# A change to a kernel

A Trainium2 kernel in Tile for eight cores. Each change is traced through the code before it is run; then its result is given, and at the end why.

## The inputs

From the reference program:

~~~python
D_MODEL = 2048
BATCH = 1
SEQ = 256
DEPTH = 1
MLSTM_HEADS = 4
MLSTM_QK_DIM = 256
MLSTM_V_DIM = 512
MLSTM_QK_WIDTH = MLSTM_HEADS * MLSTM_QK_DIM
MLSTM_WIDTH = MLSTM_HEADS * MLSTM_V_DIM
CHUNK = 64
N_GATE_COLS = 4 * MLSTM_HEADS
LRU_WIDTH = D_MODEL
LRU_BLOCKS = 16
LRU_BLOCK_DIM = LRU_WIDTH // LRU_BLOCKS
LRU_C = 8.0
CONV_W = 4
CONV_LEFT = 2
N_DIR = 2
NORM_EPS = 1e-6
N_IN = 2 * MLSTM_QK_WIDTH + 3 * MLSTM_WIDTH + N_GATE_COLS + 2 * LRU_WIDTH + 2 * D_MODEL
kernel_name = "hybrid_mlstm_rglru_gated_parallel_encoder"
_drawn_inputs = setup_float32
def setup_float32(seed: int = 0) -> dict:
    key = jax.random.key(0)
    ks = jax.random.split(key, 16)
    f32 = jnp.float32
    nrm = lambda k, shape, scale: jax.random.normal(k, shape, f32) * scale
    x = jax.random.normal(ks[0], (BATCH, SEQ, D_MODEL), f32)
    norm_g = 1.0 + nrm(ks[1], (DEPTH, D_MODEL), 0.02)
    w_in = nrm(ks[2], (DEPTH, D_MODEL, N_IN), D_MODEL ** -0.5)
    i_bias = nrm(ks[3], (DEPTH, 2 * MLSTM_HEADS), 0.1)
    f_bias = 3.0 + 3.0 * jax.random.uniform(ks[4], (DEPTH, 2 * MLSTM_HEADS), f32)
    b_if = jnp.concatenate([i_bias, f_bias], axis=-1)
    head_g = 1.0 + nrm(ks[5], (DEPTH, MLSTM_WIDTH), 0.02)
    conv_w = nrm(ks[6], (DEPTH, CONV_W, LRU_WIDTH), CONV_W ** -0.5)
    conv_b = nrm(ks[7], (DEPTH, LRU_WIDTH), 0.02)
    w_rg = nrm(ks[8], (DEPTH, N_DIR, 2, LRU_BLOCKS, LRU_BLOCK_DIM, LRU_BLOCK_DIM), LRU_BLOCK_DIM ** -0.5)
    b_rg = nrm(ks[9], (DEPTH, N_DIR, 2, LRU_WIDTH), 0.02)
    u = jax.random.uniform(ks[10], (DEPTH, N_DIR, LRU_WIDTH), f32, 0.9, 0.999)
    lru_lambda = jnp.log(u) - jnp.log1p(-u)
    w_branch_a = nrm(ks[11], (DEPTH, MLSTM_WIDTH, D_MODEL), MLSTM_WIDTH ** -0.5)
    w_branch_b = nrm(ks[12], (DEPTH, LRU_WIDTH, D_MODEL), LRU_WIDTH ** -0.5)
    w_out = nrm(ks[13], (DEPTH, D_MODEL, D_MODEL), D_MODEL ** -0.5)
    final_g = 1.0 + nrm(ks[14], (D_MODEL,), 0.02)
    return {"x": x, "norm_g": norm_g, "w_in": w_in, "b_if": b_if, "head_g": head_g,
            "conv_w": conv_w, "conv_b": conv_b, "w_rg": w_rg, "b_rg": b_rg,
            "lru_lambda": lru_lambda, "w_branch_a": w_branch_a, "w_branch_b": w_branch_b,
            "w_out": w_out, "final_g": final_g}
def setup_float32(seed=0):
    import zlib
    import numpy as np
    out = dict(_drawn_inputs(seed))
    spreads = {}
    factors = {'norm_g': 4.261, 'head_g': 8.0, 'b_rg': 8.0, 'final_g': 2.783}
    for name, (base, spread) in spreads.items():
        noise = np.random.default_rng([zlib.crc32(name.encode()), seed]).standard_normal(out[name].shape)
        drawn = base * np.exp(spread * noise) if base else spread * noise
        out[name] = __import__('jax').numpy.asarray(drawn.astype(out[name].dtype))
    for name, factor in factors.items():
        out[name] = (out[name] * factor).astype(out[name].dtype)
    return out
def setup_inputs():
    return {k: jnp.asarray(v).astype(jnp.bfloat16) for k, v in setup_float32(0).items()}
~~~

## The kernel

This version passes the check below.

~~~python
import concourse.bass as bass
from concourse import mybir
from concourse.kernels.custom_comms.operand import DstId, remote_transfer
from concourse.libnrt import (
    PhysicalAddress,
    get_dma_mask_from_physical,
    logical_to_physical_core_id,
)
GROUPS = [list(range(8))]
RANK = ("core_a", "core_b", "hbm")
BF = mybir.dt.bfloat16
F32 = mybir.dt.float32
F32R = mybir.dt.float32r
ALU = mybir.AluOpType
ACT = mybir.ActivationFunctionType
P = 128
EPS = 1e-6
NEG = -1e30
DEPTH = 3
def input_shard_spec():
    return {
        "head_g": (None, RANK),
        "conv_w": (None, None, RANK),
        "conv_b": (None, RANK),
        "w_rg": (None, None, None, RANK, None, None),
        "b_rg": (None, None, None, RANK),
        "lru_lambda": (None, None, RANK),
        "w_branch_a": (None, None, RANK),
        "w_branch_b": (None, None, RANK),
        "w_out": (None, None, RANK),
        "final_g": (RANK,),
    }
def _phys(arm):
    return [
        logical_to_physical_core_id(q, arm.node_id_4 & 1, trn_type="TRN2")
        for q in range(128)
    ]
def _to(arm, rank, mask, sem, src, dst):
    lg = arm.logical % 128
    pd = _phys(arm)[lg - lg % 8 + rank]
    reach = get_dma_mask_from_physical(arm.pa.phys, pd)
    mask = mask & reach
    assert mask, (lg, rank)
    pa = PhysicalAddress.from_phys(pd)
    return remote_transfer(
        dst_ids=[DstId(rid=pa.rid, pnc=pa.pnc)],
        dma_engine_mask=mask,
        remote_sem=sem.sem,
        src=src,
        dst=dst,
    )
def _engines_to0(arm):
    ph = _phys(arm)
    base = arm.logical % 128 - arm.logical % 8
    return sum(bin(get_dma_mask_from_physical(ph[base + q], ph[base])).count("1") for q in range(8))
def kernel(tc, ins, outs):
    nc = tc.nc
    out = outs[0]
    POOL = mybir.EngineType.Pool
    with (
        tc.sbuf_pool(name="sb", bufs=1) as sb,
        tc.sbuf_pool(name="wp", bufs=1) as wp,
        tc.psum_pool(name="pj", bufs=3) as pj,
        tc.psum_pool(name="tp", bufs=2) as tp,
        tc.psum_pool(name="ms", bufs=3) as ms,
    ):
        def T(shape, dt, name):
            return sb.tile(shape, dt, name=name)
        qk = T([P, 2, 2, 256], F32R, "qk")
        ssr = T([P, 2], F32, "ssr")
        Ya = T([P, 8, 512], BF, "Ya")
        Yb = T([P, 8, 512], BF, "Yb")
        Mg = [T([P, 8, 2, P], BF, "Mg0"), T([P, 8, P], BF, "Mg1"), T([P, 8, P], BF, "Mg2")]
        Rt = [T([P, 8, 256], BF, f"Rt{t}") for t in range(2)]
        Rs = [T([P, 8, t + 1], F32, f"Rs{t}") for t in range(2)]
        for t in range(2):
            nc.vector.memset(Rt[t][:], 0.0)
            nc.vector.memset(Rs[t][:], 0.0)
        with tc.collective(
            replica_groups=GROUPS,
            shared_outs=[t[:] for t in [qk, ssr, Ya, Yb] + Mg + Rt + Rs],
            sems=11,
        ) as cc, tc.manual_schedule():
            _body(tc, nc, ins, out, cc, T, wp, pj, tp, ms, qk, ssr, Ya, Yb, Mg, Rt, Rs, POOL)
def _body(tc, nc, ins, out, cc, T, wp, pj, tp, ms, qk, ssr, Ya, Yb, Mg, Rt, Rs, POOL):
    early = tc.sbuf_pool(name="early", bufs=1)
    eb = early.__enter__()
    def E(shape, dt, name):
        return eb.tile(shape, dt, name=name)
    V, S, G, PE = nc.vector, nc.scalar, nc.gpsimd, nc.tensor
    AX = mybir.AxisListType
    sems = cc.sems
    x = ins["x"][0].rearrange("(t p) d -> p t d", p=P)
    win = ins["w_in"][0].rearrange("(k p) n -> p k n", p=P)
    xt = E([P, 2, 2048], BF, "xt")
    def xload(c):
        nc.sync.dma_start(out=xt[:, :, c * 512:(c + 1) * 512], in_=x[:, :, c * 512:(c + 1) * 512])
    for c in range(4):
        xload(c)
    pid = nc.sync.partition_id()
    wt_ = E([P, P], BF, "wt_")
    V.memset(wt_[:], 1.0)
    pidv = nc.vector.partition_id()
    pidg = nc.gpsimd.partition_id()
    wps = pj.tile([P, P], F32, name="p")
    def warmup(n):
        for _ in range(n):
            PE.matmul(wps[:], lhsT=wt_[:], rhs=wt_[:], start=True, stop=True)
    ng = E([16, P], BF, "ng")
    vr = T([24, P], BF, "vr")
    r2 = lambda ap: ap.rearrange("(b p) -> b p", p=P)
    nc.scalar.dma_start(out=ng[:], in_=ins["norm_g"][0].rearrange("(k p) -> k p", p=P))
    nc.scalar.dma_start(out=vr[20:24], in_=ins["lru_lambda"][0].rearrange("d (b p) -> (d b) p", p=P))
    nc.scalar.dma_start(out=vr[2:10], in_=ins["conv_w"][0].rearrange("t (b p) -> (t b) p", p=P))
    loads = []
    def load(dst, src, after=None):
        i = nc.sync.dma_start(out=dst, in_=src)
        for dep in ([loads[-DEPTH if len(loads) > 5 else -DEPTH - 1]] if len(loads) >= DEPTH + 1 else []) + ([after] if after else []):
            tc.add_manual_dep(
                i.ins, dep.ins.name,
                mybir.DependencyInfo(mybir.DependencyClass.Sync, mybir.DependencyReason.DATA),
                reason="bounded number of loads in flight, behind exchanges that are due")
        loads.append(i)
        return i
    wsl = [wp.tile([P, 16, 256], BF, name=f"w{i}") for i in range(6)]
    def whalf(slot, view, h, after=None):
        load(wsl[slot][:, h * 8:h * 8 + 8], view[:, h * 8:h * 8 + 8], after)
    def wload(slot, view, after=None):
        whalf(slot, view, 0, after)
        whalf(slot, view, 1)
        return wsl[slot]
    def cols(base):
        return win[:, :, bass.ds(pid * 256 + base, 256)]
    def rows(name):
        return ins[name][0].rearrange("(k p) n -> p k n", p=P)
    wxb = wsl[1]
    for q in range(4):
        load(wxb[:, q * 4:q * 4 + 4], cols(8208)[:, q * 4:q * 4 + 4])
    wv = wload(0, cols(2048))
    wqk = wload(2, win[:, :, bass.ds((pid % 2) * 1024 + (pid // 2) * 256, 256)])
    wg = T([P, 16, 16], BF, "wg")
    load(wg[:], win[:, :, 8192:8208])
    wrg = T([P, 2, 2, 2, P], BF, "wrg")
    for d in range(2):
        load(wrg[:, d], ins["w_rg"][0, d].rearrange("g b c e -> c g b e"))
    wzb = wload(3, cols(10256))
    wo = wload(4, cols(4096))
    idb = T([P, P], BF, "idb")
    idf = T([P, P], F32, "idf")
    zf = T([P, P], F32, "zf")
    ones_b = T([P, P], BF, "ones_b")
    up = T([P, P], BF, "up")
    lo = T([P, P], BF, "lo")
    mkF = T([P, 256], F32, "mkF")
    mkB = T([P, 256], F32, "mkB")
    quart = T([P, 1], F32, "quart")
    mhalf = T([P, 2], F32, "mhalf")
    warm = T([P, 1], F32, "warm")
    G.memset(ones_b[:], 1.0)
    G.memset(quart[:], 0.25 + 2.0 ** -25)
    G.memset(mhalf[:], -0.5)
    S.activation(warm[:], quart[:], ACT.Softplus)
    G.affine_select(out=idb[:], in_=ones_b[:], pattern=[[-1, P]], compare_op=ALU.is_equal,
                    fill=0.0, base=0, channel_multiplier=1)
    G.dma_start(out=vr[10:12], in_=r2(ins["conv_b"][0]))
    G.dma_start(out=vr[12:20], in_=ins["b_rg"][0].rearrange("d g (b p) -> (d g b) p", p=P))
    G.dma_start(out=vr[0:2], in_=r2(ins["head_g"][0]))
    bif = T([P, 16], BF, "bif")
    G.dma_start(out=bif[:], in_=ins["b_if"][0].partition_broadcast(P))
    fg = T([P, 256], BF, "fg")
    G.dma_start(out=fg[:], in_=ins["final_g"][:].partition_broadcast(P))
    G.tensor_copy(idf[:], idb[:])
    id2 = T([P, P], BF, "id2")
    G.tensor_tensor(out=id2[:], in0=idb[:], in1=idb[:], op=ALU.add)
    G.affine_select(out=up[:], in_=ones_b[:], pattern=[[1, P]], compare_op=ALU.is_ge,
                    fill=0.0, base=0, channel_multiplier=-1)
    G.affine_select(out=lo[:], in_=ones_b[:], pattern=[[-1, P]], compare_op=ALU.is_ge,
                    fill=0.0, base=0, channel_multiplier=1)
    xpad = T([P, 2, 260], F32, "xpad")
    G.memset(xpad[:], 0.0)
    warmup(20)
    gp = ms.tile([P, 64], BF, name="m")
    PE.transpose(gp[:, 0:16], ng[:], idb[:16, :16])
    gcol = T([P, 16], F32, "gcol")
    V.tensor_copy(gcol[:], gp[:, 0:16])
    hT = T([P, 16, 256], BF, "hT")
    hR = E([P, 16, 256], F32R, "hR")
    sq = T([P, 2, 2], F32, "sq")
    junk = [E([P, 1024], BF, f"junk{i}") for i in range(2)]
    pts = [tp.tile([P, 4, 256], BF, name="t") if i < 2 else ms.tile([P, 4, 256], BF, name="m") for i in range(4)]
    def transposes(k4):
        for kk in range(4):
            c = (k4 * 4 + kk) * P
            for t in range(2):
                PE.transpose(pts[k4][:, kk, t * P:(t + 1) * P], xt[:, t, c:c + P], idb[:])
    def evacs(dst, k4, k0=0, k1=4):
        for kk in range(k0, k1):
            k = k4 * 4 + kk
            if k4 % 2:
                S.activation(dst[:, k, :], pts[k4][:, kk, :], ACT.Copy, scale=gcol[:, k:k + 1])
            else:
                V.tensor_scalar(dst[:, k, :], pts[k4][:, kk, :], gcol[:, k:k + 1], None, op0=ALU.mult)
    def sumsq_s(t, h):
        S.activation(junk[0][:], xt[:, t, h * 1024:(h + 1) * 1024], ACT.Square, accum_out=sq[:, h, t:t + 1])
    def sumsq_v(t, h):
        xv = xt[:, t, h * 1024:(h + 1) * 1024]
        V.scalar_tensor_tensor(out=junk[1][:], in0=xv, scalar=1.0, in1=xv,
                               op0=ALU.mult, op1=ALU.mult, accum_out=sq[:, h, t:t + 1])
    pxb = [pj.tile([P, 256], F32, name="p") for _ in range(2)]
    def xbmm(k0, k1):
        for c in range(2):
            for k in range(k0, k1):
                PE.matmul(pxb[c][:], lhsT=wxb[:, k, c * P:(c + 1) * P], rhs=hT[:, k, :],
                          start=(k == 0), stop=(k == 15))
    for k4 in range(4):
        transposes(k4)
    warmup(8)
    evacs(hT, 0)
    evacs(hT, 1)
    sumsq_v(1, 0)
    evacs(hT, 2)
    evacs(hT, 3)
    sumsq_s(0, 0)
    for q in range(4):
        xbmm(q * 4, q * 4 + 4)
        if q == 2:
            PE.transpose(gp[:, 32:56], vr[:], idb[:24, :24])
    sumsq_v(1, 1)
    sumsq_v(0, 1)
    rst = T([P, 2], F32, "rst")
    V.tensor_tensor(out=rst[:], in0=sq[:, 0], in1=sq[:, 1], op=ALU.add)
    V.tensor_scalar(rst[:], rst[:], 1.0 / 2048, EPS, op0=ALU.mult, op1=ALU.add)
    vec = T([P, 24], F32, "vec")
    V.tensor_copy(vec[:], gp[:, 32:56])
    lam = vec[:, 20:24]
    brh = T([P, 8], F32, "brh")
    V.tensor_scalar(brh[:], vec[:, 12:20], 0.5, None, op0=ALU.mult)
    hg4 = T([P, 2], F32, "hg4")
    V.tensor_scalar(hg4[:], vec[:, 0:2], 0.25, None, op0=ALU.mult)
    le = T([P, 4], F32, "le")
    S.activation(le[:], lam, ACT.Softplus, scale=-1.0)
    rstd = T([P, 2], F32, "rstd")
    G.tensor_tensor(out=rstd[:], in0=rst[:], in1=mhalf[:], op=ALU.pow)
    G.memset(zf[:], 0.0)
    G.memset(mkF[:], 0.0)
    G.memset(mkB[:], 0.0)
    G.affine_select(out=mkF[:, P:], in_=zf[:], pattern=[[-1, P]], compare_op=ALU.is_ge,
                    fill=NEG, base=0, channel_multiplier=1)
    G.affine_select(out=mkB[:, :P], in_=zf[:], pattern=[[1, P]], compare_op=ALU.is_ge,
                    fill=NEG, base=0, channel_multiplier=-1)
    class Proj:
        def __init__(self, w, rhs=hT):
            self.ps = pj.tile([P, 2, 256], F32, name="p")
            self.w, self.rhs = w, rhs
        def mm(self, c, k0=0, k1=16):
            for k in range(k0, k1):
                PE.matmul(self.ps[:, c, :], lhsT=self.w[:, k, c * P:(c + 1) * P], rhs=self.rhs[:, k, :],
                          start=(k == 0), stop=(k == 15))
    rp = ms.tile([P, 256], F32, name="m")
    for t in range(2):
        PE.transpose(rp[:, t * P:(t + 1) * P], rstd[:, t:t + 1].to_broadcast([P, P]), idf[:])
    evacs(hR, 1)
    evacs(hR, 3)
    rrow = T([P, 256], F32, "rrow")
    V.tensor_copy(rrow[:], rp[:])
    rrow2 = rrow[:].unsqueeze(1).to_broadcast([P, 2, 256])
    for b in range(2):
        V.tensor_tensor(out=xpad[:, b, 2:258], in0=pxb[b][:], in1=rrow[:], op=ALU.mult)
    vg = [pj.tile([P, 256], F32, name="p") for _ in range(2)]
    for kh in range(2):
        for t in range(2):
            for k in range(kh * 8, kh * 8 + 8):
                PE.matmul(vg[t][:], lhsT=hT[:, k, t * P:(t + 1) * P], rhs=wv[:, k, :],
                          start=(k == 0), stop=(k == 15))
    xc = T([P, 2, 256], BF, "xc")
    acc = [T([P, 2, 256], F32, f"acc{i}") for i in range(2)]
    cw = lambda t, b: vec[:, 2 + 2 * t + b:3 + 2 * t + b]
    for b in range(2):
        S.activation(acc[0][:, b], xpad[:, b, 0:256], ACT.Identity, scale=cw(0, b),
                     bias=vec[:, 10 + b:11 + b])
    evacs(hR, 0)
    evacs(hR, 2)
    hc = T([P, 4], F32, "hc")
    V.tensor_scalar(hc[:], le[:], -4.0, None, op0=ALU.mult)
    for b in range(2):
        V.scalar_tensor_tensor(out=acc[1][:, b], in0=xpad[:, b, 1:257], scalar=cw(1, b),
                               in1=acc[0][:, b], op0=ALU.mult, op1=ALU.add)
    for b in range(2):
        V.scalar_tensor_tensor(out=acc[0][:, b], in0=xpad[:, b, 2:258], scalar=cw(2, b),
                               in1=acc[1][:, b], op0=ALU.mult, op1=ALU.add)
    for b in range(2):
        V.scalar_tensor_tensor(out=xc[:, b], in0=xpad[:, b, 3:259], scalar=cw(3, b),
                               in1=acc[0][:, b], op0=ALU.mult, op1=ALU.add)
    xo = T([P, 2, 256], BF, "xo")
    G.tensor_copy(xo[:], xt[:, :, bass.ds(pidg * 256, 256)])
    wR = E([P, 16, 256], F32R, "wR")
    G.tensor_copy(wR[:, 0:4, :], wqk[:, 0:4, :])
    S.copy(wR[:, 4:8, :], wqk[:, 4:8, :])
    G.tensor_copy(wR[:, 8:12, :], wqk[:, 8:12, :])
    S.copy(wR[:, 12:16, :], wqk[:, 12:16, :])
    vb = [T([P, 256], BF, f"vb{t}") for t in range(2)]
    for t in range(2):
        S.activation(vb[t][:], vg[t][:, 0:256], ACT.Copy, scale=rstd[:, t:t + 1])
    pqk = Proj(wR, hR)
    pqk.mm(0)
    pg = ms.tile([P, 2, 16], F32, name="m")
    for t in range(2):
        for k in range(16):
            PE.matmul(pg[:, t, :], lhsT=hT[:, k, t * P:(t + 1) * P], rhs=wg[:, k, :],
                      start=(k == 0), stop=(k == 15))
    gt = T([P, 2, 4], F32, "gt")
    hsel = bass.ds(pidv // 2, 4, step=4)
    gr = [T([P, 16], F32, f"gr{t}") for t in range(2)]
    for t in range(2):
        V.scalar_tensor_tensor(out=gr[t][:], in0=pg[:, t, :], scalar=rstd[:, t:t + 1], in1=bif[:],
                               op0=ALU.mult, op1=ALU.add)
    for t in range(2):
        V.tensor_copy(gt[:, t, :], gr[t][:, hsel])
    ig, fgt = gt[:, :, 0:2], gt[:, :, 2:4]
    fe = T([P, 2, 2], F32, "fe")
    S.activation(fe[:], fgt, ACT.Softplus, scale=-1.0)
    lfs = T([P, 3, 2, 2], BF, "lfs")
    lr = T([P, 2, 2], F32, "lr")
    V.tensor_copy(lfs[:, 0], fe[:])
    V.tensor_tensor(out=lr[:], in0=fe[:], in1=lfs[:, 0], op=ALU.subtract)
    V.tensor_copy(lfs[:, 1], lr[:])
    V.tensor_tensor(out=lfs[:, 2], in0=lr[:], in1=lfs[:, 1], op=ALU.subtract)
    th = T([P, 2, 2, 512], F32, "th")
    a = T([P, 2, 512], F32, "a")
    def gates(g):
        for d in range(2):
            gp2 = ms.tile([P, 2, 256], F32, name="m")
            for b in range(2):
                PE.matmul(gp2[:, b, :], lhsT=wrg[:, d, g, b, :], rhs=xc[:, b, :], start=True, stop=True)
            for b in range(2):
                S.activation(th[:, d, g, b * 256:(b + 1) * 256], gp2[:, b, :], ACT.Tanh,
                             scale=0.5, bias=brh[:, d * 4 + g * 2 + b:d * 4 + g * 2 + b + 1])
    gates(0)
    for d in range(2):
        for b in range(2):
            sl = slice(b * 256, (b + 1) * 256)
            h_ = hc[:, d * 2 + b:d * 2 + b + 1]
            S.activation(a[:, d, sl], th[:, d, 0, sl], ACT.Exp, scale=h_, bias=h_)
    pqk.mm(1)
    bp = ms.tile([P, 2, 2, 3], F32, name="m")
    part = lambda t, d: lfs[:, :, t, d]
    PE.matmul(bp[:, 0, 0, :], lhsT=up[:], rhs=part(0, 0), start=True, stop=True)
    PE.matmul(bp[:, 1, 0, :], lhsT=up[:], rhs=part(1, 0), start=True, stop=False)
    PE.matmul(bp[:, 1, 0, :], lhsT=ones_b[:], rhs=part(0, 0), start=False, stop=True)
    PE.matmul(bp[:, 1, 1, :], lhsT=lo[:], rhs=part(1, 1), start=True, stop=True)
    PE.matmul(bp[:, 0, 1, :], lhsT=lo[:], rhs=part(0, 1), start=True, stop=False)
    PE.matmul(bp[:, 0, 1, :], lhsT=ones_b[:], rhs=part(1, 1), start=False, stop=True)
    bc = T([P, 2, 2], F32, "bc")
    V.tensor_reduce(out=bc[:], in_=bp[:], axis=AX.X, op=ALU.add)
    ac = T([P, 2, 2], F32, "ac")
    V.tensor_tensor(out=ac[:], in0=ig, in1=bc[:], op=ALU.add)
    mqk = T([P, 2, 256], F32R, "mqk")
    imqk = V.tensor_tensor(out=mqk[:], in0=pqk.ps[:], in1=rrow2, op=ALU.mult)
    early.__exit__(None, None, None)
    late = tc.sbuf_pool(name="late", bufs=1)
    lb = late.__enter__()
    def L(shape, dt, name):
        return lb.tile(shape, dt, name=name)
    for arm in tc.SwitchCoreId([POOL], n=256):
        r = arm.logical % 8
        cc.remote_dma_fused([
            _to(arm, r, 0x00FF, sems[0], mqk[:], qk[:, r & 1]),
            _to(arm, r ^ 1, 0xFF00, sems[0], mqk[:], qk[:, r & 1]),
        ])
    cc.wait_inc(sems[0], 16, acquire=[qk[:]])
    wz = wload(5, cols(6144), after=imqk)
    wga = wload(1, cols(12304))
    wgb = wload(0, cols(14352))
    wbb = wsl[2]
    whalf(2, rows("w_branch_b"), 0)
    def evac(ps, name):
        e = L([P, 2, 256], BF, name)
        V.tensor_tensor(out=e[:], in0=ps[:], in1=rrow2, op=ALU.mult)
        return e
    def tanh_half(e, name):
        t_ = L([P, 2, 256], BF, name)
        S.activation(t_[:], e[:], ACT.Tanh, scale=0.5)
        return t_
    fl = lambda t_: t_[:].rearrange("p c s -> p (c s)")
    pzb = Proj(wzb)
    pzb.mm(0, 0, 6)
    ap_ = ms.tile([P, 2, 256], F32, name="m")
    for d in range(2):
        for t in range(2):
            PE.transpose(ap_[:, d, t * P:(t + 1) * P],
                         ac[:, t, d:d + 1].to_broadcast([P, P]), idf[:])
    pzb.mm(0, 6, 16)
    am = T([P, 4, 256], F32, "am")
    wt = gm = am
    mrow = T([P, 4], F32, "mrow")
    nm = T([P, 4], F32, "nm")
    den = T([P, 4], F32, "den")
    blocks = [
        (0, 0, 0, slice(0, P), mkF[:, P:]),
        (1, 0, 1, slice(0, 256), mkF[:]),
        (2, 1, 0, slice(0, 256), mkB[:]),
        (3, 1, 1, slice(P, 256), mkB[:, :P]),
    ]
    for i, d, j, r, mk in blocks:
        V.tensor_tensor(out=am[:, i, r], in0=ap_[:, d, r], in1=mk, op=ALU.add)
    for i, d, j, r, mk in blocks:
        V.tensor_reduce(out=mrow[:, i:i + 1], in_=am[:, i, r], axis=AX.X, op=ALU.max)
    V.tensor_scalar(mrow[:], mrow[:], 0.0, None, op0=ALU.max)
    V.tensor_scalar(nm[:], mrow[:], -1.0, None, op0=ALU.mult)
    bd = bc[:].rearrange("p t d -> p d t")
    em = T([P, 4], F32, "em")
    V.tensor_tensor(out=em[:].rearrange("p (d t) -> p d t", d=2),
                    in0=bd, in1=mrow[:].rearrange("p (d t) -> p d t", d=2), op=ALU.subtract)
    for i, d, j, r, mk in blocks:
        S.activation(wt[:, i, r], am[:, i, r], ACT.Exp, bias=nm[:, i:i + 1])
    S.activation(em[:], em[:], ACT.Exp)
    a2 = T([P, 2, 512], F32, "a2")
    for d in range(2):
        V.scalar_tensor_tensor(out=a2[:, d], in0=a[:, d], scalar=1.0, in1=a[:, d],
                               op0=ALU.min, op1=ALU.mult)
    gates(1)
    sp = ms.tile([P, 2, 256], F32, name="m")
    for j in range(2):
        for dt in range(2):
            PE.matmul(sp[:, j, :], lhsT=qk[:, 0, dt, j * P:(j + 1) * P], rhs=qk[:, 1, dt, :],
                      start=(dt == 0), stop=(dt == 1))
    pzb.mm(1)
    po = Proj(wo)
    po.mm(0)
    for i, d, j, r, mk in blocks:
        V.scalar_tensor_tensor(out=gm[:, i, r], in0=sp[:, j, r], scalar=1.0 / 16, in1=wt[:, i, r],
                               op0=ALU.mult, op1=ALU.mult, accum_out=den[:, i:i + 1])
    V.scalar_tensor_tensor(out=nm[:], in0=den[:], scalar=-1.0, in1=den[:], op0=ALU.mult, op1=ALU.max)
    V.tensor_tensor(out=nm[:], in0=nm[:], in1=em[:], op=ALU.max)
    rd = T([P, 4], F32, "rd")
    V.reciprocal(rd[:], nm[:])
    pm = L([P, 2, 256], BF, "pm")
    V.tensor_scalar(pm[:, 0, :], gm[:, 2, :], rd[:, 2:3], None, op0=ALU.mult)
    V.tensor_scalar(pm[:, 1, :], gm[:, 1, :], rd[:, 1:2], None, op0=ALU.mult)
    V.scalar_tensor_tensor(out=pm[:, 0, :P], in0=gm[:, 0, :P], scalar=rd[:, 0:1], in1=pm[:, 0, :P],
                           op0=ALU.mult, op1=ALU.add)
    V.scalar_tensor_tensor(out=pm[:, 1, P:], in0=gm[:, 3, P:], scalar=rd[:, 3:4], in1=pm[:, 1, P:],
                           op0=ALU.mult, op1=ALU.add)
    zb = evac(pzb.ps, "zb")
    u = T([P, 2, 512], F32, "u")
    xcf = xc[:].rearrange("p b s -> p (b s)")
    ptp = tp.tile([P, 2, 256], BF, name="t")
    for s in range(2):
        for j in range(2):
            PE.transpose(ptp[:, s, j * P:(j + 1) * P], pm[:, j, s * P:(s + 1) * P], idb[:])
    pT = L([P, 2, 256], BF, "pT")
    S.copy(pT[:], ptp[:])
    tzb = tanh_half(zb, "tzb")
    S.activation(a2[:, 0], a2[:, 0], ACT.Sqrt, bias=quart[:], scale=-0.25)
    for d in range(2):
        V.scalar_tensor_tensor(out=u[:, d], in0=th[:, d, 1], scalar=1.0, in1=xcf, op0=ALU.add, op1=ALU.mult)
    gzb = L([P, 512], BF, "gzb")
    V.scalar_tensor_tensor(out=gzb[:], in0=fl(tzb), scalar=1.0, in1=fl(zb), op0=ALU.add, op1=ALU.mult)
    po.mm(1)
    hp = ms.tile([P, 2, 256], F32, name="m")
    for c in range(2):
        for s in range(2):
            PE.matmul(hp[:, c, :], lhsT=vb[s][:, c * P:(c + 1) * P], rhs=pT[:, s, :],
                      start=(s == 0), stop=(s == 1))
    hsq = L([P, 2, 256], BF, "hsq")
    S.activation(hsq[:], hp[:], ACT.Square)
    S.activation(a2[:, 1], a2[:, 1], ACT.Sqrt, bias=quart[:], scale=-0.25)
    o = evac(po.ps, "o")
    to = tanh_half(o, "to")
    pz = Proj(wz)
    pz.mm(0)
    sp2 = ms.tile([P, 2], F32, name="m")
    for j in range(2):
        for c in range(2):
            PE.matmul(sp2[:, j:j + 1], lhsT=hsq[:, c, j * P:(j + 1) * P], rhs=ones_b[:, 0:1],
                      start=(c == 0), stop=(c == 1))
    hl = T([P, 2, 512], F32, "hl")
    def scan(d):
        V.tensor_tensor(out=u[:, d], in0=u[:, d], in1=a2[:, d], op=ALU.mult)
        for b in range(2):
            sl = slice(b * 256, (b + 1) * 256)
            rev = slice(None, None, -1 if d else 1)
            V.tensor_tensor_scan(out=hl[:, d, sl][:, rev], data0=a[:, d, sl][:, rev],
                                 data1=u[:, d, sl][:, rev], initial=0.0, op0=ALU.mult, op1=ALU.add)
    scan(0)
    ssl = T([P, 2], F32, "ssl")
    issl = V.tensor_copy(ssl[:], sp2[:])
    for arm in tc.SwitchCoreId([POOL], n=256):
        r = arm.logical % 8
        cc.remote_dma_fused([_to(arm, r ^ 1, 0xFFFF, sems[1], ssl[:], ssr[:])])
    cc.wait_inc(sems[1], 16, acquire=[ssr[:]])
    whalf(2, rows("w_branch_b"), 1, after=issl)
    pz.mm(1)
    scan(1)
    hn = T([P, 2], F32, "hn")
    V.tensor_tensor(out=hn[:], in0=ssl[:], in1=ssr[:], op=ALU.add)
    V.tensor_scalar(hn[:], hn[:], 1.0 / 512, EPS, op0=ALU.mult, op1=ALU.add)
    hr = T([P, 2], F32, "hr")
    G.tensor_tensor(out=hr[:], in0=hn[:], in1=mhalf[:], op=ALU.pow)
    hb = T([P, 512], F32, "hb")
    V.tensor_tensor(out=hb[:], in0=hl[:, 0], in1=hl[:, 1], op=ALU.add)
    yb = L([P, 512], BF, "yb")
    iyb = V.scalar_tensor_tensor(out=yb[:], in0=hb[:], scalar=0.5, in1=gzb[:], op0=ALU.mult, op1=ALU.mult)
    inc = cc.remote_dma_broadcast_einops(Yb[:], yb[:], remote_sem=sems[2], repeat="R p f -> S p R f")
    cc.wait_inc(sems[2], inc, acquire=[Yb[:]])
    wba = wload(3, rows("w_branch_a"))
    z = evac(pz.ps, "z")
    tz = tanh_half(z, "tz")
    pga = Proj(wga)
    pga.mm(0)
    hrp = ms.tile([P, 256], F32, name="m")
    for t in range(2):
        PE.transpose(hrp[:, t * P:(t + 1) * P], hr[:, t:t + 1].to_broadcast([P, P]), idf[:])
    pga.mm(1)
    hrr = L([P, 256], F32, "hrr")
    S.copy(hrr[:], hrp[:])
    gz = L([P, 512], F32, "gz")
    V.scalar_tensor_tensor(out=gz[:], in0=fl(tz), scalar=1.0, in1=fl(z), op0=ALU.add, op1=ALU.mult)
    V.scalar_tensor_tensor(out=gz[:], in0=fl(to), scalar=1.0, in1=gz[:], op0=ALU.add, op1=ALU.mult)
    hs = L([P, 2, 256], F32, "hs")
    ya = L([P, 512], BF, "ya")
    for c in range(2):
        V.scalar_tensor_tensor(out=hs[:, c], in0=hp[:, c], scalar=hg4[:, c:c + 1], in1=hrr[:],
                               op0=ALU.mult, op1=ALU.mult)
    iya = V.tensor_tensor(out=ya[:], in0=fl(hs), in1=gz[:], op=ALU.mult)
    inc = cc.remote_dma_broadcast_einops(Ya[:], ya[:], remote_sem=sems[3], repeat="R p f -> S p R f")
    cc.wait_inc(sems[3], inc, acquire=[Ya[:]])
    pgb = Proj(wgb)
    pgb.mm(0)
    pgb.mm(1)
    ga = evac(pga.ps, "ga")
    tga = tanh_half(ga, "tga")
    gb = evac(pgb.ps, "gb")
    tgb = tanh_half(gb, "tgb")
    wout = wload(4, rows("w_out"), after=iya)
    warm2 = T([P, 1], F32, "warm2")
    S.activation(warm2[:], quart[:], ACT.Sqrt)
    epsc = T([P, 1], F32, "epsc")
    G.memset(epsc[:], EPS)
    def branch(ps, w, Y, c, t):
        for k in range(16):
            PE.matmul(ps, lhsT=w[:, k, c * P:(c + 1) * P],
                      rhs=Y[:, k // 2, (k % 2) * 256 + t * P:(k % 2) * 256 + (t + 1) * P],
                      start=(k == 0), stop=(k == 15))
    def gated(dst, g, ps):
        V.scalar_tensor_tensor(out=dst, in0=g, scalar=1.0, in1=ps, op0=ALU.add, op1=ALU.mult)
    def merged(i, t, cs, m2, psa):
        m1 = L([P, len(cs), P], F32, f"m1{i}")
        gated(m1[:], tga[:, cs[0]:cs[-1] + 1, t * P:(t + 1) * P], psa)
        m = L([P, len(cs) * P], BF, f"mm{i}")
        V.tensor_tensor(out=m[:].rearrange("p (c s) -> p c s", s=P), in0=m1[:], in1=m2, op=ALU.add)
        if len(cs) == 2:
            dst, src, pat = Mg[i][:].rearrange("p r c s -> p r (c s)"), m[:], "R p f -> S p R f"
        else:
            dst, src, pat = Mg[i][:], m[:], "R p f -> S p R f"
        inc = cc.remote_dma_broadcast_einops(dst, src, remote_sem=sems[4 + i], repeat=pat)
        cc.wait_inc(sems[4 + i], inc, acquire=[Mg[i][:]])
    m2 = [L([P, 2, P], F32, f"m2{t}") for t in range(2)]
    for t in range(2):
        psb = pj.tile([P, 2, P], F32, name="p")
        for c in range(2):
            branch(psb[:, c, :], wbb, Yb, c, t)
        gated(m2[t][:], tgb[:, :, t * P:(t + 1) * P], psb[:])
        if t == 0:
            psa = pj.tile([P, 2, P], F32, name="p")
            for c in range(2):
                branch(psa[:, c, :], wba, Ya, c, t)
            merged(0, 0, [0, 1], m2[0][:], psa[:])
        else:
            for c in range(2):
                psa = pj.tile([P, 1, P], F32, name="p")
                branch(psa[:, 0, :], wba, Ya, c, t)
                merged(1 + c, 1, [c], m2[1][:, c:c + 1, :], psa[:])
    op0 = pj.tile([P, 256], F32, name="p")
    op1 = [tp.tile([P, P], F32, name="t") for _ in range(2)]
    PE.matmul(op0[:], lhsT=id2[:], rhs=xo[:, 0, :], start=True, stop=False)
    for c in range(2):
        for r in range(8):
            PE.matmul(op0[:], lhsT=Mg[0][:, r, c, :], rhs=wout[:, r * 2 + c, :],
                      start=False, stop=(c == 1 and r == 7))
    for h in range(2):
        PE.matmul(op1[h][:], lhsT=id2[:], rhs=xo[:, 1, h * P:(h + 1) * P], start=True, stop=False)
    for c in range(2):
        for h in range(2):
            for r in range(8):
                PE.matmul(op1[h][:], lhsT=Mg[1 + c][:, r, :], rhs=wout[:, r * 2 + c, h * P:(h + 1) * P],
                          start=False, stop=(c == 1 and r == 7))
    yss = [T([P, n], F32, f"yss{n}") for n in (1, 2)]
    sd = [L([P, 256], BF, "sd0"), L([P, P], BF, "sd1"), L([P, P], BF, "sd2")]
    fo = [L([P, 8, 256], BF, f"fo{t}") for t in range(2)]
    fs = T([P, 2], F32, "fs")
    fr = T([P, 2], F32, "fr")
    def scaled(i, ps, f0, f1):
        V.scalar_tensor_tensor(out=sd[i][:], in0=ps, scalar=0.5, in1=fg[:, f0:f1], op0=ALU.mult, op1=ALU.mult)
    def square(dst, i, ps):
        jk = L([P, ps.shape[-1]], BF, f"jk{i}")
        S.activation(jk[:], ps, ACT.Square, scale=0.5, accum_out=dst)
    def to0(arm, i, src, dst):
        cc.remote_dma_fused([_to(arm, 0, 0xFFFF, sems[i], src, dst)])
    def arrived(arm, i, dst):
        cc.wait_inc(sems[i], _engines_to0(arm), acquire=[dst])
    of = out[0].rearrange("(t p) (r f) -> t p r f", p=P, f=256)
    def rms(t, src):
        V.tensor_reduce(out=fs[:, t:t + 1], in_=src, axis=AX.XY, op=ALU.add)
        S.activation(fs[:, t:t + 1], fs[:, t:t + 1], ACT.Sqrt, scale=1.0 / 2048, bias=epsc[:])
        V.reciprocal(fr[:, t:t + 1], fs[:, t:t + 1])
    def store(t, rs):
        V.tensor_scalar(fo[t][:, rs], Rt[t][:, rs], fr[:, t:t + 1], None, op0=ALU.mult)
        nc.sync.dma_start(out=of[t][:, rs], in_=fo[t][:, rs])
    square(yss[0][:], 0, op0[:])
    scaled(0, op0[:], 0, 256)
    for arm in tc.SwitchCoreId([POOL], n=256):
        r = arm.logical % 8
        to0(arm, 7, yss[0][:], Rs[0][:, r])
        to0(arm, 8, sd[0][:], Rt[0][:, r])
        if r == 0:
            arrived(arm, 7, Rs[0][:])
            arrived(arm, 8, Rt[0][:])
    rms(0, Rs[0][:])
    scaled(1, op1[0][:], 0, P)
    square(yss[1][:, 0:1], 1, op1[0][:])
    store(0, slice(0, 4))
    square(yss[1][:, 1:2], 2, op1[1][:])
    scaled(2, op1[1][:], P, 256)
    for arm in tc.SwitchCoreId([POOL], n=256):
        r = arm.logical % 8
        to0(arm, 9, sd[1][:], Rt[1][:, r, 0:P])
        to0(arm, 10, yss[1][:], Rs[1][:, r])
        to0(arm, 9, sd[2][:], Rt[1][:, r, P:256])
        if r == 0:
            arrived(arm, 10, Rs[1][:])
            arrived(arm, 9, Rt[1][:])
            arrived(arm, 9, Rt[1][:])
    store(0, slice(4, 8))
    rms(1, Rs[1][:])
    for rr in range(4):
        store(1, slice(rr * 2, rr * 2 + 2))
    late.__exit__(None, None, None)
~~~

## The check

Each version is built for the chip and then run in the instruction-level simulator with its race detector on. The run must end, and the outputs must be finite and agree with the reference within bounds. A version can fail by a data race, a semaphore race, a deadlock, NaN or inf, wrong values, a read of memory that it has not written, or a refusal by the build. The simulator fills memory that was never written with NaN and refuses most reads of bytes that still belong to an earlier tile. Tile gives a tile its slot at its first write; tiles of one tag take their slots in the order in which the code first writes them, while other ready work may be reordered; a deadlock over slots is found when the kernel is built.

## Change 1, to the kernel above

~~~diff
--- before.py
+++ after.py
@@ -73,9 +73,6 @@
         Mg = [T([P, 8, 2, P], BF, "Mg0"), T([P, 8, P], BF, "Mg1"), T([P, 8, P], BF, "Mg2")]
         Rt = [T([P, 8, 256], BF, f"Rt{t}") for t in range(2)]
         Rs = [T([P, 8, t + 1], F32, f"Rs{t}") for t in range(2)]
-        for t in range(2):
-            nc.vector.memset(Rt[t][:], 0.0)
-            nc.vector.memset(Rs[t][:], 0.0)
         with tc.collective(
             replica_groups=GROUPS,
             shared_outs=[t[:] for t in [qk, ssr, Ya, Yb] + Mg + Rt + Rs],
@@ -368,6 +365,9 @@
             _to(arm, r ^ 1, 0xFF00, sems[0], mqk[:], qk[:, r & 1]),
         ])
     cc.wait_inc(sems[0], 16, acquire=[qk[:]])
+    for t in range(2):
+        G.memset(Rt[t][:], 0.0)
+        G.memset(Rs[t][:], 0.0)
     wz = wload(5, cols(6144), after=imqk)
     wga = wload(1, cols(12304))
     wgb = wload(0, cols(14352))
~~~

### Trace

1. Hunk one deletes the four Vector memsets of `Rt[0]`, `Rt[1]`, `Rs[0]`, `Rs[1]` in front of `tc.collective`. Hunk two adds four Pool memsets of the same tiles after `cc.wait_inc(sems[0], 16, acquire=[qk[:]])`. Shapes are `Rt[t]` [128, 8, 256] bf16, `Rs[0]` [128, 8, 1] fp32 and `Rs[1]` [128, 8, 2] fp32. No tag, PSUM bank, index or semaphore argument changes.

2. Legality. All four targets are SBUF, the value is 0.0, and Pool memset into bf16 and fp32 SBUF is already used on `xpad` and `ones_b`. Pool touches no PSUM here. `G` is bound at the top of `_body`, and `Rt` and `Rs` are parameters. The operands are legal.

3. Allocation. Are the tiles without a slot when `shared_outs` lists them? `qk`, `ssr`, `Ya`, `Yb` and the three `Mg` tiles enter the same list with no earlier write, so the list accepts a tile in that state. `Rt` and `Rs` now take that form. They live in `sb` under distinct names with bufs=1, so no other tile shares their slots, and the close of `early` does not touch them. Space totals do not change.

4. Is unwritten memory read on cores 1 to 7? `to0` always targets rank 0, so `Rt` on core 5 receives nothing, yet `rms(0, Rs[0][:])` and `store(0, ...)` run on every core. Trip t=0 of the new loop writes all of `Rt[0]` and `Rs[0]`, and t=1 all of `Rt[1]` and `Rs[1]`. They stand ahead of the readers, and Tile tracks this local Pool to Vector dependency. With Rs=0, the square root gives sqrt(1e-6)=1e-3, its reciprocal is 1000, and 0 times 1000 is 0. No NaN arises.

5. On core 0, can a remote row land before or during the memset? That would lose a row or race. The first remote write is `to0(arm, 7, yss[0][:], Rs[0][:, r])`. On core q, `yss[0]` squares `op0`, which reads `Mg[0][:, r, c, :]` for r=0..7, including r=0 from core 0. `wait_inc(sems[4], inc, acquire=[Mg[0][:]])` needs all contributions.

6. Does core 0's `Mg[0]` contribution follow its memsets? Its `m` needs `psa`, built from `wba` and `Ya`. `Ya` holds core 0's own row, and `ya` reads `hs`, which reads `hrr`, from the transpose of `hr`. `hr` is `G.tensor_tensor(out=hr[:], ..., op=ALU.pow)`, behind the four memsets on the Pool queue. Thus the route is memset, `hr`, `hrp`, `hrr`, `hs`, `ya`, `Ya`, `Mg[0]`, `op0`, `yss[0]`, remote write.

7. The first link needs care, since program order on Pool is not a barrier between Q7 cores. The Trainium skill's GPSIMD Engine Reference says each core takes its own share of N before N+1, and that an instruction completes only when all eight have finished. `hr` spans 128 partitions, so all eight cores finish their memset shares before `hr` completes. The writes are drained at completion. PE waits on that completion, so the link closes.

8. The later messages: `sd[0]` into `Rt[0]` is sent with the same `op0` dependency. `sd[1]`, `sd[2]` and `yss[1]` come from `op1`, which reads `Mg[1]` and `Mg[2]` from every core. Core 0's own sends to itself read the same data. All follow the memsets by the same route.

9. Could the added Pool work close a cycle? The memsets sit after the wait for 16 on `sems[0]`, whose senders issue before their own memsets: core r sends to r and r^1 ahead of its wait. For pair 0/1, both sends precede both waits. The next Pool work, the `ssl` send, merely starts later. No peer's send on `sems[0]` needs a memset, so no cycle closes.

10. Semaphore counts: the loop has no increment visible to `sems[0..10]`; waits on 7 to 10 keep `_engines_to0(arm)`. Neighbouring Pool instructions read or write `mqk`, `qk` and `ssl`, which are separate from `Rt` and `Rs`.

11. Weighing. Entry to the collective no longer comes after the zeroing, so any entry handshake does not protect it. The riskiest new access is core 0's `G.memset(Rt[t][:], 0.0)` against peers' remote rows; the line that closes it is the `hr` power on Pool, feeding `ya` and so every peer's `op0`. Whether the builder objects to a local write to a shared output before its acquire is not shown by the printed lines. The forecast is that the version passes.

Verdict before the run: it passes the check (chance of passing: 80 in 100).

### Result

The version passed the check.

## Why change 1 passed

A near version read memory that it had not written, or went out of bounds:

~~~text
concourse.bass_interp.WorkerFailure: Worker process crashed during simulation: 3 (exit code 1), 4 (exit code 1), 5 (exit code 1), 6 (exit code 1), 7 (exit code 1), 8 (exit code 1)
Worker 3 raised RuntimeError: Attempt to read data for sbuf tensor Rs0_118 (id: 15) accessed memory that's uninitialized
(The other workers' errors are in this exception's `raised`, and on stderr.)
~~~

From that version to this one:

~~~diff
--- before.py
+++ after.py
@@ -366,4 +366,7 @@
         ])
     cc.wait_inc(sems[0], 16, acquire=[qk[:]])
+    for t in range(2):
+        G.memset(Rt[t][:], 0.0)
+        G.memset(Rs[t][:], 0.0)
     wz = wload(5, cols(6144), after=imqk)
     wga = wload(1, cols(12304))
~~~

The easiest place to break is core 0. Every core sends into its `Rs[0][:, r]` and `Rt[0][:, r]`, and core 0's zeroing no longer comes before `tc.collective`. A late memset there would race with the rows or erase them.

The rule, from the code and the Trainium skill's GPSIMD Engine Reference, is a chain of completed work: Pool's order up to `hr`, then data. `G.tensor_tensor(out=hr[:], ..., op=ALU.pow)` follows the memsets on Pool and spans all 128 partitions from start 0. Each Q7 core finishes its memset share first, and `hr` completes only when all eight are done. Core 0's `hr` feeds `hrr`, `hs` and `ya`. Its `ya` row enters every peer's `Ya`, then `psa`, `Mg[0]`, `op0`, and at last `yss[0]` and `sd[0]`. The `op1` results need the same `Ya`. No peer can send before core 0 has zeroed.

Cores 1 to 7 receive nothing in `Rs` or `Rt`, because `to0` targets rank 0, yet `rms(0, Rs[0][:])` runs on all of them. The near version lacks only the four `G.memset` writes, and worker 3 stopped with a read of `Rs0_118` that is "uninitialized". That message matches `V.tensor_reduce` over `Rs[0]` as likely the first reader. The memsets supply those bytes.

On a chip. No chip run of this version is shown, and a pass in the simulator leaves that open.

The trace in hindsight. The forecast was right. Steps 5 to 7 decided it: core 0's memsets precede its `hr`, and every peer's send needs core 0's `ya`. Step 4 named the reader that the near version's message points to.

Step 9 places the memsets behind "the wait for 16" as if Pool executed that wait, which is false, although the code order that it gives is right: `cc.wait_inc` by default executes nothing, and memsets of `Rt` and `Rs` do not touch `qk`, so that wait does not hold them. Its conclusion stands.

Step 11 left open whether the builder objects to a local write to a shared output inside the collective. The pass settles that for these tiles. It also settles step 3's question, since `Rt` and `Rs` were accepted in `shared_outs` without an earlier write.

To carry over. When the zeroing of a remotely written buffer moves inside the collective, trace a chain of completion (here Pool's order up to `hr`, then data) from the receiver's memset to every sender's first write, and check that cores which receive nothing still write what they later read.
